# A change to a kernel

A Trainium2 kernel in Tile for eight cores. Each change is traced through the code before it is run; then its result is given, and at the end why.

## The inputs

From the reference program:

~~~python
D_MODEL = 1024
BATCH = 1
SEQ = 256
DEPTH = 2
DEC_BATCH = 1
DEC_SEQ = 512
PAST_LEN = 128
F32 = jnp.float32
NORM_EPS = 1e-6
HEAD_DIM = 64
ROT_DIM = HEAD_DIM // 4
ROPE_THETA = 500000.0
A_PATTERNS = ((128, 1), (512, 4), (2048, 16))
A_GROUPS = len(A_PATTERNS)
A_HEADS = 6
A_WIDTH = A_HEADS * HEAD_DIM
A_QKV = A_GROUPS * A_WIDTH
B_HEADS = 4
B_HEAD_DIM = 128
B_WIDTH = B_HEADS * B_HEAD_DIM
B_CONV = 3
B_CHUNK = 64
C_HEADS = 4
C_QK_DIM = HEAD_DIM
C_V_DIM = 2 * C_QK_DIM
C_QK_WIDTH = C_HEADS * 2 * C_QK_DIM
C_WIDTH = C_HEADS * C_V_DIM
C_QBLK = 128
N_BRANCH = 3
BRANCH_WIDTH = A_WIDTH + B_WIDTH + C_WIDTH
D_FF = -(-8 * D_MODEL // (3 * 256)) * 256
IN_SPLITS = (A_QKV, A_QKV, A_QKV, B_WIDTH, B_WIDTH, B_WIDTH, 4 * B_HEADS,
             C_QK_WIDTH, C_QK_WIDTH, C_WIDTH, N_BRANCH * D_MODEL)
IN_COLS = sum(IN_SPLITS)
IN_OFFSETS = tuple(int(v) for v in np.cumsum(IN_SPLITS)[:-1])
kernel_name = "hybrid_dilated_mlstm_diffattn_encoder"
def setup_float32(seed: int = 0) -> dict:
    key = jax.random.key(0)
    ks = jax.random.split(key, 24)
    def nrm(k, shape, scale):
        return jax.random.normal(k, shape, F32) * scale
    def gain(k, shape):
        return 1.0 + 0.05 * jax.random.normal(k, shape, F32)
    forget_mask = jnp.array([0.0, 1.0, 0.0, 1.0], F32)[None, :, None]
    forget_init = jnp.linspace(3.0, 6.0, B_HEADS, dtype=F32)[None, None, :]
    return {
        "x_prompt": nrm(ks[0], (BATCH, SEQ, D_MODEL), 1.0),
        "x_sample": nrm(ks[1], (DEC_BATCH, DEC_SEQ, D_MODEL), 1.0),
        "norm1_g": gain(ks[2], (DEPTH, D_MODEL)),
        "w_in": nrm(ks[3], (DEPTH, D_MODEL, IN_COLS), D_MODEL ** -0.5),
        "a_qn_g": gain(ks[4], (DEPTH, HEAD_DIM)),
        "a_kn_g": gain(ks[5], (DEPTH, HEAD_DIM)),
        "b_conv_w": nrm(ks[6], (DEPTH, B_CONV, B_WIDTH), B_CONV ** -0.5),
        "b_conv_b": nrm(ks[7], (DEPTH, B_WIDTH), 0.02),
        "b_wq": nrm(ks[8], (DEPTH, B_HEADS, B_HEAD_DIM, B_HEAD_DIM), B_HEAD_DIM ** -0.5),
        "b_wk": nrm(ks[9], (DEPTH, B_HEADS, B_HEAD_DIM, B_HEAD_DIM), B_HEAD_DIM ** -0.5),
        "b_gate_bias": nrm(ks[10], (DEPTH, 4, B_HEADS), 0.1) + forget_mask * forget_init,
        "b_hn_g": gain(ks[11], (DEPTH, B_WIDTH)),
        "c_qn_g": gain(ks[12], (DEPTH, C_QK_DIM)),
        "c_kn_g": gain(ks[13], (DEPTH, C_QK_DIM)),
        "c_lambda": nrm(ks[14], (DEPTH, 4, C_QK_DIM), 0.1),
        "c_hn_g": gain(ks[15], (DEPTH, C_V_DIM)),
        "w_branch": nrm(ks[16], (DEPTH, BRANCH_WIDTH, D_MODEL), B_WIDTH ** -0.5),
        "w_out": nrm(ks[17], (DEPTH, D_MODEL, D_MODEL), D_MODEL ** -0.5),
        "norm2_g": gain(ks[18], (DEPTH, D_MODEL)),
        "w_ffn_in": nrm(ks[19], (DEPTH, D_MODEL, 2 * D_FF), D_MODEL ** -0.5),
        "w_ffn_out": nrm(ks[20], (DEPTH, D_FF, D_MODEL), D_FF ** -0.5),
    }
def setup_float32(seed=0):
    import zlib
    import numpy as np
    out = dict(_drawn_inputs(seed))
    spreads = {}
    factors = {'a_qn_g': 8.0, 'a_kn_g': 8.0}
    for name, (base, spread) in spreads.items():
        noise = np.random.default_rng([zlib.crc32(name.encode()), seed]).standard_normal(out[name].shape)
        drawn = base * np.exp(spread * noise) if base else spread * noise
        out[name] = jnp.asarray(drawn.astype(out[name].dtype))
    for name, factor in factors.items():
        out[name] = (out[name] * factor).astype(out[name].dtype)
    return out
def setup_inputs():
    return {k: jnp.asarray(v).astype(jnp.bfloat16) for k, v in setup_float32(0).items()}
~~~

## The kernel

This version passes the check below. Parts that the changes do not touch are left out, as marked.

~~~python
import math
import ml_dtypes
import numpy as np
import concourse.bass as bass
from concourse import mybir
BF = mybir.dt.bfloat16
HF = mybir.dt.float16
F32 = mybir.dt.float32
AF = mybir.ActivationFunctionType
ALU = mybir.AluOpType
AX = mybir.AxisListType
EPS = 1e-6
NEG = -1e30
DEPTH = 2
SEC_T1, SEC_T2, SEC_T3, SEC_CQ, SEC_CK, SEC_BC, SEC_BO, SEC_VN, SEC_VC = 0, 128, 256, 384, 512, 640, 768, 896, 1232
NW = 1360
CLAMP = 1e18
def input_shard_spec():
    return {}
def _consts():
    c = {}
    i = np.arange(128)
# ... lines 23 to 50 left out
    C = np.ones((64, 768))
    S = np.zeros((64, 768))
# ... lines 53 to 56 left out
    C = np.concatenate([C, C], 0)
    S = np.concatenate([S, S], 0)
# ... lines 59 to 72 left out
    ch = np.concatenate([c[n] for n in half], 1).astype(np.float16)
# ... lines 74 to 91 left out
def kernel(tc, ins, outs):
# ... lines 93 to 103 left out
    with ExitStack() as es:
# ... lines 105 to 107 left out
        sp = es.enter_context(tc.sbuf_pool(name="sp", bufs=1))
        wk = es.enter_context(tc.sbuf_pool(name="wk", bufs=2))
        bw = es.enter_context(tc.sbuf_pool(name="bw", bufs=7))
        f2 = es.enter_context(tc.sbuf_pool(name="f2", bufs=6))
        f3 = es.enter_context(tc.sbuf_pool(name="f3", bufs=3))
# ... lines 113 to 118 left out
        def PR():
            return pr.tile([128, 512], F32, name="prt")
        def PN():
            return pn.tile([128, 512], F32, name="pnt")
        def PA():
            return pa.tile([128, 512], F32, name="pat")
        def PV():
            return pv_.tile([128, 512], F32, name="pvt")
        CH = ((0, 512), (512, 768))
        cb = sp.tile([128, cb_np.shape[1]], BF, name="cb")
        ch = sp.tile([128, ch_np.shape[1]], HF, name="ch")
        cf = sp.tile([128, 512], F32, name="cf")
        ct = sp.tile([128, 2560], BF, name="ct")
        def K(n):
            o, w = coff[n]
            return (ch if n in ("I", "BLK", "ROT", "CT", "ST") else cb)[:, o : o + w]
        identf, trif, trib, onef = cf[:, 0:128], cf[:, 128:256], cf[:, 256:384], cf[:, 384:512]
        xT = sp.tile([128, 2, 8, 48], F32, name="xT")
        XG = sp.tile([128, 8, 768], HF, name="XG")
        XN = sp.tile([128, 8, 768], HF, name="XN")
# ... lines 139 to 144 left out
        rows = sp.tile([32, 128], BF, name="rows")
        rows2 = sp.tile([22, 128], BF, name="rows2")
# ... lines 147 to 159 left out
        grow = sp.tile([128, 2, 16], BF, name="grow")
        lamr = sp.tile([128, 2, 256], BF, name="lamr")
# ... lines 162 to 166 left out
        prm = sp.tile([128, 56], F32, name="prm")
        ps = PA()
        psb = ps.bitcast(BF)
        ibf = sp.tile([54, 54], BF, name="ibf")
        nc.vector.tensor_copy(ibf[:], K("I")[0:54, 0:54])
        nc.tensor.transpose(psb[:, 0:32], rows[0:32, :], ibf[0:32, 0:32])
        nc.vector.tensor_copy(prm[:, 0:32], psb[:, 0:32])
        def n1g(l):
            return prm[:, l * 8 : l * 8 + 8]
        def n2g(l):
            return prm[:, 16 + l * 8 : 24 + l * 8]
        def gcol(l, i):
            return prm[:, 32 + 2 * i + l : 33 + 2 * i + l]
        def bcf(l, i):
            o = (42 + 3 * l + i) if i < 3 else {3: 48, 4: 50, 5: 52, 6: 54}[i] + l
            return prm[:, o : o + 1]
        epsc = sp.tile([128, 4], F32, name="epsc")
        nc.vector.memset(epsc[:, 0:1], EPS)
        nc.vector.memset(epsc[:, 1:2], -math.log(8.0))
        nc.vector.memset(epsc[0:64, 2:3], -math.log(8.0))
        nc.vector.memset(epsc[64:128, 2:3], 0.0)
        nc.vector.memset(epsc[:, 3:4], 0.0)
        eps = epsc[:, 0:1]
        lam = sp.tile([128, 2], F32, name="lam")
        chg = sp.tile([128, 2], F32, name="chg")
        nc.scalar.preload_act_table_set("natural_log_exp_and_others")
        wi = wp.tile([128, 8, NW], BF, name="wi")
        wbq = wp.tile([128, 2, 128], BF, name="wbq")
        rg = es.enter_context(tc.sbuf_pool(name="rg", bufs=7))
        def chunk():
            return rg.tile([128, 4096], BF, name="ring")
        def load_in(l):
            W = ins["w_in"][l].rearrange("(k p) c -> p k c", p=128)
            def ld(dst, off, n, base):
                nc.sync.dma_start(out=wi[:, :, dst : dst + n], in_=W[:, :, bass.ds(base + off, n)])
            def small():
                nc.sync.dma_start(out=wbq[:, 0, :], in_=ins["b_wq"][l, bass.ds(hh, 1), :, :].rearrange("a d e -> (a d) e"))
                nc.sync.dma_start(out=wbq[:, 1, :], in_=ins["b_wk"][l, bass.ds(hh, 1), :, :].rearrange("a d e -> (a d) e"))
# ... lines 205 to 226 left out
        def load_gate(l, hold=None):
            W = ins["w_in"][l].rearrange("(k p) c -> p k c", p=128)
            for j in range(6):
                t = chunk()
                v = t[:].rearrange("p (k c) -> p k c", k=8)
                d = nc.sync.dma_start(out=v, in_=W[:, :, 6544 + j * 512 : 6544 + j * 512 + 512])
                if hold is not None:
                    tc.add_manual_dep(d.ins, hold, mybir.DependencyInfo(mybir.DependencyClass.Sync, mybir.DependencyReason.DATA), reason="hold")
                wts["g", j] = v
        def load_branch(l):
            Wb = ins["w_branch"][l]
            V = Wb[0:384, :].rearrange("(k p) c -> p k c", p=128)
# ... lines 239 to 243 left out
            V = Wb[384:1408, :].rearrange("(k p) c -> p k c", p=128)
# ... lines 245 to 250 left out
        def load_out(l):
            V = ins["w_out"][l].rearrange("(k p) c -> p k c", p=128)
            for j in range(2):
                t = chunk()
                v = t[:].rearrange("p (k c) -> p k c", c=1024)
                nc.sync.dma_start(out=v, in_=V[:, 4 * j : 4 * j + 4, :])
                for h in range(4):
                    wts["o", j * 4 + h] = v[:, h, :]
        def load_ffn(l):
            V = ins["w_ffn_in"][l].rearrange("(k p) c -> p k c", p=128)
# ... lines 261 to 265 left out
            U = ins["w_ffn_out"][l]
# ... lines 267 to 271 left out
        GROUP = [list(range(8))]
        def bcast(out_ap, in_ap, **kw):
            with tc.collective(replica_groups=GROUP, shared_outs=[out_ap], sems=1) as cc:
                (recv,) = cc.sems
                inc = cc.remote_dma_broadcast_einops(out_ap, in_ap, remote_sem=recv, **kw)
                cc.wait_inc(recv, inc, acquire=[out_ap])
        xnT = sp.tile([128, 2, 8, 48], HF, name="xnT")
        xTk = xT[:].rearrange("p h k c -> p k h c")
        XNf = XN[:].rearrange("p k f -> p (k f)")
        pTb = sp.tile([128, 8, 192], BF, name="pTb")
        SO = sp.tile([128, 8, 192], HF, name="SO")
        nc.gpsimd.memset(SO[:], 0.0)
        V0 = sp.tile([128, 6, 128], HF, name="V0")
        V12 = sp.tile([128, 6, 2, 128], HF, name="V12")
        VBC = sp.tile([128, 6, 2, 130], HF, name="VBC")
# ... lines 287 to 289 left out
        cpad = sp.tile([128, 772], HF, name="cpad")
        nc.gpsimd.memset(cpad[:], 0.0)
        nMa = sp.tile([128, 768], BF, name="nMa")
        nMb = sp.tile([128, 768], BF, name="nMb")
        nc.gpsimd.memset(nMa[:], 0.0)
        nc.gpsimd.memset(nMb[:], 0.0)
        q0z = sp.tile([128, 768], HF, name="q0z")
        q1z = sp.tile([128, 768], HF, name="q1z")
        q2z = sp.tile([128, 768], HF, name="q2z")
        k2z = sp.tile([128, 768], HF, name="k2z")
        qCz = sp.tile([128, 2, 384], HF, name="qCz")
# ... lines 301 to 305 left out
        cumz = sp.tile([128, 2, 6], F32, name="cumz")
        nc.gpsimd.memset(cumz[:], 0.0)
        xb = f3.tile([128, 768], F32, name="f3k").bitcast(BF)[0:96, 0:1024]
        def rms_T(gt, h):
            xg = f3.tile([128, 768], F32, name="f3k")[:, 0:384].rearrange("p (k t) -> p k t", k=8)
            ps = PA()
            sq = bw.tile([128, 512], HF, name="bfw").bitcast(BF)[:, 0:384].rearrange("p (k t) -> p k t", k=8)
            nc.scalar.activation(sq, xT[:, h, :, :], AF.Square)
            nc.gpsimd.tensor_tensor(xg, xT[:, h, :, :], gt.unsqueeze(2).to_broadcast([128, 8, 48]), op=ALU.mult)
            for k in range(8):
                lo = nc.tensor.matmul(ps[:, 0:48], K("ONE"), sq[:, k, :], start=(k == 0), stop=(k == 7))
            r = f2.tile([128, 512], F32, name="f2k")[:, 0:48]
            nc.scalar.activation(r, ps[:, 0:48], AF.Ln, scale=1.0 / 1024, bias=eps)
            nc.scalar.activation(r, r, AF.Exp, scale=-0.5)
            for k0 in range(0, 8, 4) if h == 0 else (0,):
                k1 = k0 + 4 if h == 0 else 8
                nc.vector.tensor_tensor(xnT[:, h, k0:k1, :], xg[:, k0:k1, :], r.unsqueeze(1).to_broadcast([128, k1 - k0, 48]), op=ALU.mult)
            return lo
        def keep_warm(n, after, PP=None, src=None):
            if n == 0:
                return after
            with tc.issue_after(after.ins):
                ps = (PP or PV)()
                for _ in range(n):
                    mm_ = nc.tensor.matmul(ps[:, 0 : 512 if src is None else 384], K("IB") if src is None else K("I"), cb[:, 0:512] if src is None else src[:, 0:384], start=True, stop=True)
            return mm_
        def xgh(h):
            return XGf[:, h * 3072 : h * 3072 + 3072].rearrange("p (r f) -> p r f", r=8)
        def ag(h):
            bcast(xgh(h), xnT[:, h, :, :].rearrange("p k t -> p (k t)"), repeat="R p f -> S p R f")
        def sigmoid_from(dst, src, shape, neg_bias=None):
            e = f2.tile([128, 512], F32, name="f2k")
            ev = e[0 : shape[0], 0 : shape[1]]
            if neg_bias is None:
                nc.scalar.activation(ev, src, AF.Exp, scale=-1.0)
            else:
                nc.scalar.activation(ev, src, AF.Exp, scale=-1.0, bias=neg_bias)
            nc.vector.tensor_scalar(ev, ev, CLAMP, None, op0=ALU.min)
            nc.scalar.activation(ev, ev, AF.Ln, bias=1.0)
            return nc.scalar.activation(dst, ev, AF.Exp, scale=-1.0)
        def local_norm():
            g = n1g(0)
            st = wk.tile([128, 6], F32, name="stl")
            xns = {}
            order = (0, 1, 4, 5, 2, 3)
            for it, t in enumerate(order):
                junk = f2.tile([128, 512], F32, name="f2k").bitcast(BF)[:, :]
# ... lines 353 to 356 left out
                if t in (1, 3, 5):
                    ss = st[:, t - 1 : t + 1]
                    nc.scalar.activation(ss, ss, AF.Ln, scale=1.0 / 1024, bias=eps)
                    nc.scalar.activation(ss, ss, AF.Exp, scale=-0.5)
                    for u_ in (t - 1, t):
                        xn = f2.tile([128, 512], F32, name="f2k").bitcast(HF)[:, :]
                        nc.vector.tensor_scalar(xn, xa[:, u_, :], st[:, u_ : u_ + 1], None, op0=ALU.mult)
                        xns[u_] = xn
                    if t == 3:
                        lastp = keep_warm(6, lastp, PA, ch)
                    for k4 in range(2):
                        ps = PR() if k4 == 0 else PN()
                        psb = ps.bitcast(HF)
                        for kk in range(4):
                            for j in range(2):
                                k = k4 * 4 + kk
                                lastp = nc.tensor.transpose(psb[:, kk * 256 + j * 128 : kk * 256 + j * 128 + 128], xns[t - 1 + j][:, k * 128 : k * 128 + 128], K("I"))
                        dst = XN[:, k4 * 4 : k4 * 4 + 4, (t - 1) * 128 : (t + 1) * 128]
                        if k4 == 1:
# ... lines 376 to 380 left out
        def own_xn():
            for t in range(2):
                nc.scalar.activation(xnT[:, t, :, 0:16], XN[:, :, bass.ds(pid * 16 + (512 + t * 128), 16)], AF.Copy)
                nc.scalar.activation(xnT[:, t, :, 16:48], XN[:, :, bass.ds(pid * 32 + t * 256, 32)], AF.Copy)
        for l in range(DEPTH):
            sig = w1.tile([128, 24, 96], HF, name="sig")
            def gates(js, PP):
                for j in js:
                    ps = PP()
                    for mm in range(4):
                        for k in range(8):
                            nc.tensor.matmul(ps[:, mm * 96 : mm * 96 + 96], wts["g", j][:, k, mm * 128 : mm * 128 + 128], xnT[:, :, k, :], start=(k == 0), stop=(k == 7))
                    sigmoid_from(sig[:, j * 4 : j * 4 + 4, :].rearrange("p k t -> p (k t)"), ps[:, 0:384], (128, 384))
# ... lines 394 to 413 left out
            def proj(sec, h):
                ps = PR()
                for k in range(8):
                    nc.tensor.matmul(ps[:, 0:256], wi[:, k, sec : sec + 128], XN[:, k, h * 256 : h * 256 + 256], start=(k == 0), stop=(k == 7))
                for k in range(8):
                    nc.tensor.matmul(ps[:, 256:384], wi[:, k, sec : sec + 128], XN[:, k, 512 + h * 128 : 640 + h * 128], start=(k == 0), stop=(k == 7))
                return ps
            def pieces(h):
                return ((0, 256, h * 256), (256, 384, 512 + h * 128))
            def proj_half(sec):
                ps = PR()
                for k in range(8):
                    nc.tensor.matmul(ps[:, 0:256], wi[:, k, sec : sec + 128], XN[:, k, bass.ds(th * 256, 256)], start=(k == 0), stop=(k == 7))
                for k in range(8):
                    mmi = nc.tensor.matmul(ps[:, 256:384], wi[:, k, sec : sec + 128], XN[:, k, bass.ds(512 + th * 128, 128)], start=(k == 0), stop=(k == 7))
                return [(ps, 0, 384, mmi)]
            def qk_norm(ps, gi, ebias, C, S, pcs, dsts):
                n = 384
                sq = bw.tile([128, 512], HF, name="bfw").bitcast(BF)
                raw = bw.tile([128, 512], HF, name="bfw")
# ... lines 434 to 440 left out
                r = f2.tile([128, 512], F32, name="f2k")
                nc.scalar.activation(r[:, 0:n], sps[:, 0:n], AF.Ln, bias=eps)
                nc.scalar.activation(r[:, 0:n], r[:, 0:n], AF.Exp, scale=-0.5, bias=ebias)
                ta = bw.tile([128, 512], HF, name="bfw")
                tb = bw.tile([128, 512], HF, name="bfw")
# ... lines 446 to 453 left out
            CT_, ST_ = K("CT"), K("ST")
            k01 = w1.tile([128, 768], HF, name="k01")
            kC = w1.tile([128, 768], HF, name="kC")
            def qk(sec, gi, ebias, h, dsts):
                qk_norm(proj(sec, h), gi, ebias, CT_[:, h * 384 : h * 384 + 384], ST_[:, h * 384 : h * 384 + 384], pieces(h), dsts)
            def t1(h):
                qk(SEC_T1, 0, epsc[:, 1:2], h, [(q0z[0:64, :], 0, 64), (q1z[64:128, :], 64, 128)])
            def t2(h):
                qk(SEC_T2, 1, epsc[:, 3:4], h, [(k01[:], 0, 128)])
            def t3(h):
                qk(SEC_T3, 2, epsc[:, 2:3], h, [(q2z[64:128, :], 0, 64), (k2z[64:128, :], 64, 128)])
            def ck(h):
                qk(SEC_CK, 4, epsc[:, 3:4], h, [(kC[:], 0, 128)])
            def bc(h):
                ps = proj(SEC_BC, h)
                nc.vector.tensor_copy(cpad[:, 1 + h * 256 : 257 + h * 256], ps[:, 0:256])
                nc.vector.tensor_copy(cpad[:, 515 + h * 128 : 643 + h * 128], ps[:, 256:384])
            G = w1.tile([128, 6, 16], F32, name="G")
            def vnat(ts):
                for t in ts:
                    ps = PV()
                    for k in range(8):
                        lt = XN[:, k, t * 128 : t * 128 + 128]
                        nc.tensor.matmul(ps[:, 0:336], lt, wi[:, k, SEC_VN : SEC_VN + 336], start=(k == 0), stop=(k == 7))
                    nc.scalar.activation(V0[:, t, 0:64], ps[:, 0:64], AF.Copy)
                    nc.vector.tensor_copy(VBC[:, t, :, 0:128], ps[:, 64:320].rearrange("p (a b) -> p a b", a=2))
                    nc.vector.tensor_tensor(G[:, t, :], ps[:, 320:336], grow[:, l, :], op=ALU.add)
# ... lines 481 to 489 left out
            dg = w1.tile([128, 3, 128], HF, name="dg")
            for j in range(3):
                nc.vector.tensor_scalar(dg[:, j, :], K("I"), bcf(l, j), None, op0=ALU.mult)
            u = w1.tile([128, 768], HF, name="u")
            kB = w1.tile([128, 768], HF, name="kB")
            qB = w1.tile([128, 384], HF, name="qB")
            for a, b in CH:
# ... lines 497 to 501 left out
                su = bw.tile([128, 512], HF, name="bfw")
# ... lines 503 to 512 left out
            gh = w1.tile([128, 6, 4], F32, name="gh")
            nc.vector.tensor_copy(gh[:].unsqueeze(3), G[:].rearrange("p t (j h) -> p t j h", j=4)[:, :, :, bass.ds(hh, 1)])
            fv = gh[:, :, 1:4:2]
            nab = w1.tile([128, 6, 2], F32, name="nab")
# ... lines 517 to 519 left out
            lf = w1.tile([128, 2, 6], F32, name="lf")
# ... lines 521 to 531 left out
            bb = w1.tile([128, 2, 6], F32, name="bb")
            nc.vector.tensor_copy(bb[:], bps[:, 0:12].rearrange("p (d t) -> p d t", d=2))
            aa = w1.tile([128, 2, 6], F32, name="aa")
            nc.vector.tensor_tensor(aa[:], gh[:, :, 0:4:2].rearrange("p t d -> p d t"), bb[:], op=ALU.subtract)
            Ms = []
            for d in range(2):
                M = f3.tile([128, 768], F32, name="f3k")
# ... lines 539 to 547 left out
            mo = w1.tile([128, 3, 2], F32, name="mo")
            for d in range(2):
                for j in range(3):
                    mj = Ms[d][:, bass.ds(th * 256 + j * 128, 128)] if j < 2 else Ms[d][:, bass.ds(th * 128 + 512, 128)]
                    junk = wk.tile([128, 128], F32, name="tmp")
                    nc.vector.scalar_tensor_tensor(junk[:], mj, 1.0, identf, op0=ALU.mult, op1=ALU.mult, accum_out=mo[:, j, d : d + 1])
            emh = w1.tile([128, 3, 2], F32, name="emh")
# ... lines 555 to 564 left out
            CQ_, SQ_ = CT_[:, bass.ds(th * 384, 384)], ST_[:, bass.ds(th * 384, 384)]
            qk_norm(ps, 3, epsc[:, 1:2], CQ_, SQ_, ((0, 384, 0),), [(qCz[0:64, 0, :], 0, 64), (qCz[64:128, 1, :], 64, 128)])
            D = XGf[:, 0:2560].rearrange("p (d f) -> p d f", d=2)
            for d in range(2):
                Xm = t5.tile([128, 1280], F32, name="t5k")
# ... lines 570 to 594 left out
            so = bw.tile([128, 512], HF, name="bfw")[:, 0:384]
            sga = sigmoid_from(so, ps[:, 0:384], (128, 384))
            sog = w1.tile([128, 384], HF, name="sog")
# ... lines 598 to 603 left out
            if l == 0:
                with tc.issue_after(sgi.ins), tc.issue_after(boi.ins), tc.issue_after(sga.ins):
                    for l_ in range(DEPTH):
                            li = 0.8 - 0.6 * math.exp(-0.3 * l_)
                            lpr = wk.tile([128, 2, 64], F32, name="lampr")
                            lv = lamr[:, l_, :].rearrange("p (a b c) -> p a b c", a=2, b=2)
                            nc.vector.tensor_tensor(lpr[:], lv[:, :, 0, :], lv[:, :, 1, :], op=ALU.mult)
                            ss = wk.tile([128, 2], F32, name="lamss")
                            nc.vector.reduce_sum(ss[:], lpr[:], axis=AX.X)
                            nc.scalar.activation(ss[:], ss[:], AF.Exp)
                            nc.vector.tensor_tensor(lam[:, l_ : l_ + 1], ss[:, 0:1], ss[:, 1:2], op=ALU.subtract)
                            nc.vector.tensor_scalar(lam[:, l_ : l_ + 1], lam[:, l_ : l_ + 1], li, None, op0=ALU.add)
                            nc.vector.tensor_scalar(chg[:, l_ : l_ + 1], bcf(l_, 5), 1.0 - li, None, op0=ALU.mult)
                    ps = PV()
                    psb = ps.bitcast(BF)
                    for k in range(8):
                        nc.tensor.transpose(psb[:, k * 96 : k * 96 + 96], xb[:, k * 128 : k * 128 + 128], K("IB")[0:96, 0:96])
                    nc.vector.tensor_copy(xTk, psb[:, 0:768].rearrange("p (k h c) -> p k h c", k=8, h=2))
            if l == 0:
                gates(range(0, 3), PR)
            def cls(tile_, t):
                if t < 4:
                    return tile_[:, t:512:4]
                return tile_[:, 512 + (t - 4) : 768 : 2]
            def nat(tile_, t):
                return tile_[:, t * 128 : t * 128 + 128]
            def window(t):
                lo, hi = (0, 512) if t < 4 else (512, 768)
                a, b = max(lo, t * 128 - 64), min(hi, t * 128 + 192)
                w0 = a - (t * 128 - 64)
                return a, b, w0
            mx = w1.tile([128, 12], BF, name="mx")
# ... lines 636 to 639 left out
                nc.tensor.matmul(ps[:, 0 : b - a], K("IB"), K("MN")[:, w0 : w0 + b - a], start=False, stop=True)
                nc.vector.reduce_max(mx[:, t : t + 1], ps[:, 0 : b - a], axis=AX.X)
                ps = PA()
                nc.tensor.matmul(ps[:, 0:256], K("IB"), K("MS") if t < 4 else K("MP"), start=True, stop=False)
# ... lines 644 to 646 left out
            ncl = bw.tile([128, 512], HF, name="bfw").bitcast(BF)[0:1, :]
# ... lines 648 to 654 left out
                    nc.tensor.transpose(psb[0:1, 512 + o : 512 + o + 128], mx[:, 6 + t : 7 + t], K("IB"))
                    nc.tensor.transpose(psb[0:1, o : o + 128], mx[:, t : t + 1], K("IB"))
# ... lines 657 to 664 left out
            mc = w1.tile([128, 6], BF, name="mc")
# ... lines 666 to 678 left out
                    nc.tensor.transpose(psb[0:1, o : o + 128], mc[:, m * 3 + t : m * 3 + t + 1], K("IB"))
            nc.scalar.activation(nMc[0:1, :], psb[0:1, 0:768], AF.Copy)
            gates(range(3, 6), PV)
            P = D
# ... lines 683 to 690 left out
            hn = w1.tile([128, 3, 128], F32, name="hn")
            hss = w1.tile([128, 3], F32, name="hss")
            dB = wk.tile([128, 3, 2], F32, name="dB")
# ... lines 694 to 707 left out
            for kind, t in work:
# ... lines 709 to 711 left out
                PT = wk.tile([128, 256], HF, name="PT")
# ... lines 713 to 716 left out
                    nc.tensor.matmul(ps[:, 0:n], K("IB"), K("MN")[:, w0 : w0 + n], start=False, stop=False)
# ... lines 718 to 723 left out
                    nc.tensor.matmul(ps[:, 0:256], K("IB"), K("MS") if t < 4 else K("MP"), start=True, stop=False)
# ... lines 725 to 733 left out
            rd = f3.tile([128, 768], F32, name="f3k")[0:64, :]
# ... lines 735 to 749 left out
            for t in range(3):
                pv = pvB[t]
                tmp = wk.tile([128, 128], F32, name="tmp")
# ... lines 753 to 757 left out
            hb = bw.tile([128, 512], HF, name="bfw")[:, 0:384].rearrange("p (t c) -> p t c", t=3)
# ... lines 759 to 765 left out
            PC = XGf[:, 2560:5120].rearrange("p (d f) -> p d f", d=2)
# ... lines 767 to 775 left out
            oc = w1.tile([128, 3, 128], F32, name="oc")
            oss = w1.tile([128, 3], F32, name="oss")
            dC = wk.tile([128, 3, 2], F32, name="dC")
            pvCb = [PN(), PN()]
            pvC = [(b_[:, 0:130], b_[:, 130:260]) for b_ in pvCb] + [(pvCb[0][:, 260:390], pvCb[1][:, 260:390])]
            for t in range(3):
                for d in range(2):
                    sb = range(4) if t < 2 else range(4, 6)
                    for s in sb:
                        a = s * 256 + t * 128 if s < 4 else 1024 + (s - 4) * 128
                        lastc = nc.tensor.matmul(pvC[t][d][:, 0:129], PC[:, d, a : a + 128], VBC[:, s, 1, 0:129], start=(s == sb[0]), stop=(s == sb[-1]))
            for j in range(2):
                nc.vector.reciprocal(dC[:, j, :].unsqueeze(2), pvCb[j][:, 0:260].rearrange("p (d c) -> p d c", d=2)[:, :, 128:129])
                nc.vector.reciprocal(dC[:, 2, j : j + 1], pvCb[j][:, 388:389])
            RO = XN[:, 0:2, :].rearrange("p a (r c) -> p (a r) c", c=192)
            with tc.collective(replica_groups=GROUP, shared_outs=[RO[:, :, 0:144]], sems=1) as cc:
                ia = cc.remote_dma_broadcast_einops(RO[:, :, 0:144], SO[:, :, 0:144], remote_sem=cc.sems[0], rearrange="R p S f -> S p R f")
                cc.wait_inc(cc.sems[0], ia, acquire=[RO[:, :, 0:144]])
            RA = w1.tile([128, 3, 96], HF, name="RA")
            nc.gpsimd.tensor_copy(RA[0:64, :, :], RO[0:64, 0:6:2, 0:96])
            nc.gpsimd.tensor_copy(RA[64:128, :, :], RO[0:64, 1:6:2, 0:96])
            wm = keep_warm(2, lastc)
            with tc.issue_after(wm.ins):
                mT = w1.tile([128, 8, 96], HF, name="mT")
                mixps = {}
                for br in (1, 0):
                    for half in range(2):
                        ps = PR() if br == 1 else PV()
                        for mm in range(4):
                            cs = slice((half * 4 + mm) * 128, (half * 4 + mm) * 128 + 128)
                            if br == 0:
                                ops = [(wts["a", a], RA[:, a, :]) for a in range(3)]
                            else:
                                ops = [(wts["b", (br - 1) * 4 + h], RO[:, 2 * h : 2 * h + 2, 48 + 48 * br : 96 + 48 * br]) for h in range(4)]
                            for j, (w, rh) in enumerate(ops):
                                mmx = nc.tensor.matmul(ps[:, mm * 96 : mm * 96 + 96], w[:, cs], rh, start=(j == 0), stop=(j == len(ops) - 1))
                        mixps[br, half] = ps
            with tc.issue_after(mmx.ins):
                nc.vector.tensor_scalar(dC[:, :, 1], dC[:, :, 1], lam[:, l : l + 1], None, op0=ALU.mult)
                for t in range(3):
                    pvc = pvC[t]
                    tmp = wk.tile([128, 128], F32, name="tmp")
                    nc.scalar.activation(tmp[:], pvc[1][:, 0:128], AF.Copy, scale=dC[:, t, 1:2])
                    nc.vector.scalar_tensor_tensor(oc[:, t, :], pvc[0][:, 0:128], dC[:, t, 0:1], tmp[:], op0=ALU.mult, op1=ALU.subtract)
                    nc.scalar.activation(tmp[:], oc[:, t, :], AF.Square, accum_out=oss[:, t : t + 1])
                nc.scalar.activation(oss[:], oss[:], AF.Ln, scale=1.0 / 128, bias=eps)
                nc.scalar.activation(oss[:], oss[:], AF.Exp, scale=-0.5)
                ob = bw.tile([128, 512], HF, name="bfw")[:, 0:384].rearrange("p (t c) -> p t c", t=3)
                ps = PA()
                psb = ps.bitcast(HF)
                for t in range(3):
                    nc.vector.tensor_scalar(ob[:, t, :], oc[:, t, :], oss[:, t : t + 1], None, op0=ALU.mult)
                    lastt = nc.tensor.transpose(psb[:, t * 128 : t * 128 + 128], ob[:, t, :], K("I"))
                nc.vector.tensor_scalar(SO[:, :, 160:192], psb[:, 0:256].rearrange("p (r c) -> p r c", r=8), chg[:, l : l + 1], None, op0=ALU.mult)
                lastso = nc.vector.tensor_scalar(SO[:, :, 144:160], psb[:, 256:384].rearrange("p (r c) -> p r c", r=8), chg[:, l : l + 1], None, op0=ALU.mult)
            with tc.collective(replica_groups=GROUP, shared_outs=[RO[:, :, 144:192]], sems=1) as cc:
                ic = cc.remote_dma_broadcast_einops(RO[:, :, 144:192], SO[:, :, 144:192], remote_sem=cc.sems[0], rearrange="R p S f -> S p R f")
                cc.wait_inc(cc.sems[0], ic, acquire=[RO[:, :, 144:192]])
            with tc.issue_after(lastso.ins):
                for br in (1, 0):
# ... lines 836 to 881 left out
            def xk(h, k0, k1):
                return xgh(h)[:, :, k0 * 48 : k1 * 48]
            PCS = ((0, 0, 4), (0, 4, 8), (1, 0, 8))
            with tc.collective(replica_groups=GROUP, shared_outs=[xk(*p_) for p_ in PCS], sems=3) as cc:
                incs = [
                    cc.remote_dma_broadcast_einops(xk(*p_), xnT[:, p_[0], p_[1] : p_[2], :].rearrange("p k t -> p (k t)"), remote_sem=cc.sems[i_], repeat="R p f -> S p R f")
                    for i_, p_ in enumerate(PCS)
                ]
                for i_, p_ in enumerate(PCS):
                    cc.wait_inc(cc.sems[i_], incs[i_], acquire=[xk(*p_)])
            hT = t5.tile([128, 3, 768], BF, name="t5k")
            hold = None
            last_layer = l == DEPTH - 1
            for h in range(2):
                for m in range(3):
                    n = 128 if m < 2 else 96
                    pgu = []
                    for gu in range(2):
                        ps = ((PR, PA), (PN, PV))[m % 2][gu]()
                        for k in range(8):
                            if hold is None:
                                with tc.issue_after(wm.ins):
                                    mm = nc.tensor.matmul(ps[0:n, 0:384], wts["f", gu][:, k, m * 128 : m * 128 + n], xgh(h)[:, :, k * 48 : k * 48 + 48], start=True, stop=False)
                                hold = mm.ins.name
                                continue
                            mm = nc.tensor.matmul(ps[0:n, 0:384], wts["f", gu][:, k, m * 128 : m * 128 + n], xgh(h)[:, :, k * 48 : k * 48 + 48], start=(k == 0), stop=(k == 7))
                        pgu.append(ps[0:n, 0:384])
                    e = f2.tile([128, 512], F32, name="f2k")
                    ev = e[0:n, 0:384]
                    nc.scalar.activation(ev, pgu[0], AF.Exp, scale=-1.0)
                    nc.vector.tensor_scalar(ev, ev, CLAMP, None, op0=ALU.min)
                    nc.scalar.activation(ev, ev, AF.Ln, bias=1.0)
                    nc.scalar.activation(ev, ev, AF.Exp, scale=-1.0)
                    nc.vector.tensor_tensor(ev, pgu[0], ev, op=ALU.mult)
                    nc.vector.tensor_tensor(hT[0:n, m, h * 384 : h * 384 + 384], pgu[1], ev, op=ALU.mult)
                if h == 0 and not last_layer:
                    load_gate(l + 1, hold)
                pT = (SO.bitcast(BF)[:], pTb[:])
                rT = [XGf.bitcast(BF)[:, (2 * h + q) * 1536 : (2 * h + q) * 1536 + 1536].rearrange("p (s f) -> p s f", s=8) for q in range(2)]
                if last_layer:
                    xoT = bw.tile([128, 512], HF, name="bfw").bitcast(BF)[:, 0:384].rearrange("p (k t) -> p k t", k=8)
                with tc.collective(replica_groups=GROUP, shared_outs=rT, sems=2) as cc:
                    incs = []
                    for q in range(2):
                        for cq_ in range(4):
                            ct_ = q * 4 + cq_
                            ps = (PR, PA, PN, PV)[ct_ % 4]()
                            for m in range(3):
                                n = 128 if m < 2 else 96
                                nc.tensor.matmul(ps[:, 0:384], wts["f2"][0:n, m, ct_ * 128 : ct_ * 128 + 128], hT[0:n, m, h * 384 : h * 384 + 384], start=(m == 0), stop=(m == 2))
# ... lines 932 to 935 left out
                            else:
                                nc.scalar.activation(dst, src, AF.Copy)
                        incs.append(cc.remote_dma_broadcast_einops(rT[q], pT[q], remote_sem=cc.sems[q], rearrange="R p S f -> S p R f"))
                    for q in range(2):
                        cc.wait_inc(cc.sems[q], incs[q], acquire=[rT[q]])
                        if h == 0:
                            ps = f2.tile([128, 512], F32, name="f2k")
                            nc.vector.reduce_sum(ps[:, 0:192], rT[q].rearrange("p s f -> p f s"), axis=AX.X)
                        else:
                            ps = PR()
                            for r in range(8):
                                nc.tensor.matmul(ps[:, 0:192], K("IB"), rT[q][:, r, :], start=(r == 0), stop=(r == 7))
                        psv = ps[:, 0:192].rearrange("p (k t) -> p k t", k=4)
                        xv = xT[:, h, q * 4 : q * 4 + 4, :]
                        nc.vector.tensor_tensor(xoT[:, q * 4 : q * 4 + 4, :] if last_layer else xv, psv, xv, op=ALU.add)
                if not last_layer:
                    rms_T(n1g(l + 1), h)
                    ag(h)
                else:
                    fins = [chunk()[0:48, :].rearrange("p (r c) -> p r c", c=512) for _ in range(2)]
                    with tc.collective(replica_groups=GROUP, shared_outs=fins, sems=2) as cc:
                        incs = []
                        for q in range(2):
                            ps = PA()
                            psb = ps.bitcast(BF)
                            for kk in range(4):
                                nc.tensor.transpose(psb[0:48, kk * 128 : kk * 128 + 128], xoT[:, q * 4 + kk, :], K("IB"))
                            xo = f2.tile([128, 512], F32, name="f2k").bitcast(BF)[0:48, 0:512]
                            if q == 0:
                                nc.vector.tensor_copy(xo, psb[0:48, 0:512])
                            else:
                                nc.scalar.activation(xo, psb[0:48, 0:512], AF.Copy)
                            incs.append(cc.remote_dma_broadcast_einops(fins[q], xo, remote_sem=cc.sems[q], repeat="R p f -> S p R f"))
                        for q in range(2):
                            cc.wait_inc(cc.sems[q], incs[q], acquire=[fins[q]])
                    for q in range(2):
                        cs = slice(q * 512, q * 512 + 512)
                        nc.sync.dma_start(out=outs[0][0, h * 128 : h * 128 + 128, cs].rearrange("(r j) c -> j r c", r=8), in_=fins[q][0:16, :, :])
                        nc.scalar.dma_start(out=outs[1][0, h * 256 : h * 256 + 256, cs].rearrange("(r j) c -> j r c", r=8), in_=fins[q][16:48, :, :])
~~~

## The check

Each version is built for the chip and then run in the instruction-level simulator with its race detector on. The run must end, and the outputs must be finite and agree with the reference within bounds. A version can fail by a data race, a semaphore race, a deadlock, NaN or inf, wrong values, a read of memory that it has not written, or a refusal by the build. The simulator fills memory that was never written with NaN and refuses most reads of bytes that still belong to an earlier tile. Tile gives a tile its slot at its first write; tiles of one tag take their slots in the order in which the code first writes them, while other ready work may be reordered; a deadlock over slots is found when the kernel is built. The race detector takes semaphore waits and drains, with what follows from them, as order. Queue order serves between TensorE's matmuls and transposes, except in the row-tile case below; on another engine it does not order a compute instruction's write after an earlier compute instruction's read, whatever the distance. It also counts as data races, when nothing orders them, two engines on one PSUM bank and 32-partition quadrant, reads included; two matmuls from different row tiles of one tiling mode into one bank and quadrant; and two Pool instructions in which different Q7 cores both read or both write the same 16 partitions, the cores being counted from each operand's start partition. A wait on an engine's compute instruction covers its earlier compute instructions. Most reads of SBUF or PSUM bytes last written under another tensor's name are refused, padding included.

## Change 1, to the kernel above

~~~diff
--- before.py
+++ after.py
@@ -188,6 +188,7 @@
         nc.vector.memset(epsc[:, 3:4], 0.0)
         eps = epsc[:, 0:1]
         lam = sp.tile([128, 2], F32, name="lam")
+        lamn = sp.tile([128, 2], F32, name="lamn")
         chg = sp.tile([128, 2], F32, name="chg")
         nc.scalar.preload_act_table_set("natural_log_exp_and_others")
         wi = wp.tile([128, 8, NW], BF, name="wi")
@@ -363,7 +364,7 @@
                         nc.vector.tensor_scalar(xn, xa[:, u_, :], st[:, u_ : u_ + 1], None, op0=ALU.mult)
                         xns[u_] = xn
                     if t == 3:
-                        lastp = keep_warm(6, lastp, PA, ch)
+                        lastp = keep_warm(8, lastp, PA, ch)
                     for k4 in range(2):
                         ps = PR() if k4 == 0 else PN()
                         psb = ps.bitcast(HF)
@@ -613,6 +614,7 @@
                             nc.scalar.activation(ss[:], ss[:], AF.Exp)
                             nc.vector.tensor_tensor(lam[:, l_ : l_ + 1], ss[:, 0:1], ss[:, 1:2], op=ALU.subtract)
                             nc.vector.tensor_scalar(lam[:, l_ : l_ + 1], lam[:, l_ : l_ + 1], li, None, op0=ALU.add)
+                            nc.vector.tensor_scalar(lamn[:, l_ : l_ + 1], lam[:, l_ : l_ + 1], -1.0, None, op0=ALU.mult)
                             nc.vector.tensor_scalar(chg[:, l_ : l_ + 1], bcf(l_, 5), 1.0 - li, None, op0=ALU.mult)
                     ps = PV()
                     psb = ps.bitcast(BF)
@@ -777,16 +779,19 @@
             oss = w1.tile([128, 3], F32, name="oss")
             dC = wk.tile([128, 3, 2], F32, name="dC")
             pvCb = [PN(), PN()]
-            pvC = [(b_[:, 0:130], b_[:, 130:260]) for b_ in pvCb] + [(pvCb[0][:, 260:390], pvCb[1][:, 260:390])]
-            for t in range(3):
-                for d in range(2):
+            pvC = [tuple(b_[:, t * 129 : t * 129 + 129] for b_ in pvCb) for t in range(3)]
+            for d in range(2):
+                for t in range(3):
                     sb = range(4) if t < 2 else range(4, 6)
                     for s in sb:
                         a = s * 256 + t * 128 if s < 4 else 1024 + (s - 4) * 128
                         lastc = nc.tensor.matmul(pvC[t][d][:, 0:129], PC[:, d, a : a + 128], VBC[:, s, 1, 0:129], start=(s == sb[0]), stop=(s == sb[-1]))
-            for j in range(2):
-                nc.vector.reciprocal(dC[:, j, :].unsqueeze(2), pvCb[j][:, 0:260].rearrange("p (d c) -> p d c", d=2)[:, :, 128:129])
-                nc.vector.reciprocal(dC[:, 2, j : j + 1], pvCb[j][:, 388:389])
+            nd = [b_[:, 0:387].rearrange("p (t c) -> p t c", t=3)[:, :, 128] for b_ in pvCb]
+            n0s = f2.tile([128, 512], F32, name="f2k")
+            nc.scalar.activation(n0s[:, 0:387], pvCb[0][:, 0:387], AF.Copy)
+            n0v = n0s[:, 0:387].rearrange("p (t c) -> p t c", t=3)
+            nc.vector.reciprocal(dC[:, :, 1], nd[1])
+            nc.vector.scalar_tensor_tensor(dC[:, :, 1], n0v[:, :, 128], lamn[:, l : l + 1], dC[:, :, 1], op0=ALU.mult, op1=ALU.mult)
             RO = XN[:, 0:2, :].rearrange("p a (r c) -> p (a r) c", c=192)
             with tc.collective(replica_groups=GROUP, shared_outs=[RO[:, :, 0:144]], sems=1) as cc:
                 ia = cc.remote_dma_broadcast_einops(RO[:, :, 0:144], SO[:, :, 0:144], remote_sem=cc.sems[0], rearrange="R p S f -> S p R f")
@@ -811,14 +816,14 @@
                                 mmx = nc.tensor.matmul(ps[:, mm * 96 : mm * 96 + 96], w[:, cs], rh, start=(j == 0), stop=(j == len(ops) - 1))
                         mixps[br, half] = ps
             with tc.issue_after(mmx.ins):
-                nc.vector.tensor_scalar(dC[:, :, 1], dC[:, :, 1], lam[:, l : l + 1], None, op0=ALU.mult)
+                sqs = f2.tile([128, 512], F32, name="f2k")
                 for t in range(3):
                     pvc = pvC[t]
-                    tmp = wk.tile([128, 128], F32, name="tmp")
-                    nc.scalar.activation(tmp[:], pvc[1][:, 0:128], AF.Copy, scale=dC[:, t, 1:2])
-                    nc.vector.scalar_tensor_tensor(oc[:, t, :], pvc[0][:, 0:128], dC[:, t, 0:1], tmp[:], op0=ALU.mult, op1=ALU.subtract)
-                    nc.scalar.activation(tmp[:], oc[:, t, :], AF.Square, accum_out=oss[:, t : t + 1])
-                nc.scalar.activation(oss[:], oss[:], AF.Ln, scale=1.0 / 128, bias=eps)
+                    nc.vector.scalar_tensor_tensor(oc[:, t, :], pvc[1][:, 0:128], dC[:, t, 1:2], n0v[:, t, 0:128], op0=ALU.mult, op1=ALU.add)
+                    nc.scalar.activation(sqs[:, t * 128 : t * 128 + 128], oc[:, t, :], AF.Square, accum_out=oss[:, t : t + 1])
+                nc.vector.scalar_tensor_tensor(dC[:, :, 0], n0v[:, :, 128], 128.0 * EPS, n0v[:, :, 128], op0=ALU.mult, op1=ALU.mult)
+                nc.vector.tensor_tensor(oss[:], oss[:], dC[:, :, 0], op=ALU.add)
+                nc.scalar.activation(oss[:], oss[:], AF.Ln, scale=1.0 / 128)
                 nc.scalar.activation(oss[:], oss[:], AF.Exp, scale=-0.5)
                 ob = bw.tile([128, 512], HF, name="bfw")[:, 0:384].rearrange("p (t c) -> p t c", t=3)
                 ps = PA()
@@ -892,6 +897,51 @@
             hT = t5.tile([128, 3, 768], BF, name="t5k")
             hold = None
             last_layer = l == DEPTH - 1
+            rTs = {}
+            def finish(h, rT):
+                if last_layer:
+                    xoT = bw.tile([128, 512], HF, name="bfw").bitcast(BF)[:, 0:384].rearrange("p (k t) -> p k t", k=8)
+                for q in range(2):
+                    if h == 0 and q == 0:
+                        ps = f2.tile([128, 512], F32, name="f2k")
+                        nc.vector.reduce_sum(ps[:, 0:192], rT[q].rearrange("p s f -> p f s"), axis=AX.X)
+                    elif h == 0:
+                        ps = f3.tile([128, 768], F32, name="f3k")
+                        rv = rT[q].rearrange("p s f -> p (s f)")
+                        nc.gpsimd.tensor_tensor(ps[:], rv[:, 0:768], rv[:, 768:1536], op=ALU.add)
+                        nc.gpsimd.tensor_tensor(ps[:, 0:384], ps[:, 0:384], ps[:, 384:768], op=ALU.add)
+                        nc.gpsimd.tensor_tensor(ps[:, 0:192], ps[:, 0:192], ps[:, 192:384], op=ALU.add)
+                    else:
+                        ps = PR()
+                        for r in range(8):
+                            nc.tensor.matmul(ps[:, 0:192], K("IB"), rT[q][:, r, :], start=(r == 0), stop=(r == 7))
+                    psv = ps[:, 0:192].rearrange("p (k t) -> p k t", k=4)
+                    xv = xT[:, h, q * 4 : q * 4 + 4, :]
+                    nc.vector.tensor_tensor(xoT[:, q * 4 : q * 4 + 4, :] if last_layer else xv, psv, xv, op=ALU.add)
+                if not last_layer:
+                    rms_T(n1g(l + 1), h)
+                    ag(h)
+                else:
+                    fins = [chunk()[0:48, :].rearrange("p (r c) -> p r c", c=512) for _ in range(2)]
+                    with tc.collective(replica_groups=GROUP, shared_outs=fins, sems=2) as cc:
+                        incs = []
+                        for q in range(2):
+                            ps = PA()
+                            psb = ps.bitcast(BF)
+                            for kk in range(4):
+                                nc.tensor.transpose(psb[0:48, kk * 128 : kk * 128 + 128], xoT[:, q * 4 + kk, :], K("IB"))
+                            xo = f2.tile([128, 512], F32, name="f2k").bitcast(BF)[0:48, 0:512]
+                            if q == 0:
+                                nc.vector.tensor_copy(xo, psb[0:48, 0:512])
+                            else:
+                                nc.scalar.activation(xo, psb[0:48, 0:512], AF.Copy)
+                            incs.append(cc.remote_dma_broadcast_einops(fins[q], xo, remote_sem=cc.sems[q], repeat="R p f -> S p R f"))
+                        for q in range(2):
+                            cc.wait_inc(cc.sems[q], incs[q], acquire=[fins[q]])
+                    for q in range(2):
+                        cs = slice(q * 512, q * 512 + 512)
+                        nc.sync.dma_start(out=outs[0][0, h * 128 : h * 128 + 128, cs].rearrange("(r j) c -> j r c", r=8), in_=fins[q][0:16, :, :])
+                        nc.scalar.dma_start(out=outs[1][0, h * 256 : h * 256 + 256, cs].rearrange("(r j) c -> j r c", r=8), in_=fins[q][16:48, :, :])
             for h in range(2):
                 for m in range(3):
                     n = 128 if m < 2 else 96
@@ -916,10 +966,12 @@
                     nc.vector.tensor_tensor(hT[0:n, m, h * 384 : h * 384 + 384], pgu[1], ev, op=ALU.mult)
                 if h == 0 and not last_layer:
                     load_gate(l + 1, hold)
+                if h == 1:
+                    with tc.issue_after(mm.ins):
+                        finish(0, rTs[0])
                 pT = (SO.bitcast(BF)[:], pTb[:])
                 rT = [XGf.bitcast(BF)[:, (2 * h + q) * 1536 : (2 * h + q) * 1536 + 1536].rearrange("p (s f) -> p s f", s=8) for q in range(2)]
-                if last_layer:
-                    xoT = bw.tile([128, 512], HF, name="bfw").bitcast(BF)[:, 0:384].rearrange("p (k t) -> p k t", k=8)
+                rTs[h] = rT
                 with tc.collective(replica_groups=GROUP, shared_outs=rT, sems=2) as cc:
                     incs = []
                     for q in range(2):
@@ -938,37 +990,4 @@
                         incs.append(cc.remote_dma_broadcast_einops(rT[q], pT[q], remote_sem=cc.sems[q], rearrange="R p S f -> S p R f"))
                     for q in range(2):
                         cc.wait_inc(cc.sems[q], incs[q], acquire=[rT[q]])
-                        if h == 0:
-                            ps = f2.tile([128, 512], F32, name="f2k")
-                            nc.vector.reduce_sum(ps[:, 0:192], rT[q].rearrange("p s f -> p f s"), axis=AX.X)
-                        else:
-                            ps = PR()
-                            for r in range(8):
-                                nc.tensor.matmul(ps[:, 0:192], K("IB"), rT[q][:, r, :], start=(r == 0), stop=(r == 7))
-                        psv = ps[:, 0:192].rearrange("p (k t) -> p k t", k=4)
-                        xv = xT[:, h, q * 4 : q * 4 + 4, :]
-                        nc.vector.tensor_tensor(xoT[:, q * 4 : q * 4 + 4, :] if last_layer else xv, psv, xv, op=ALU.add)
-                if not last_layer:
-                    rms_T(n1g(l + 1), h)
-                    ag(h)
-                else:
-                    fins = [chunk()[0:48, :].rearrange("p (r c) -> p r c", c=512) for _ in range(2)]
-                    with tc.collective(replica_groups=GROUP, shared_outs=fins, sems=2) as cc:
-                        incs = []
-                        for q in range(2):
-                            ps = PA()
-                            psb = ps.bitcast(BF)
-                            for kk in range(4):
-                                nc.tensor.transpose(psb[0:48, kk * 128 : kk * 128 + 128], xoT[:, q * 4 + kk, :], K("IB"))
-                            xo = f2.tile([128, 512], F32, name="f2k").bitcast(BF)[0:48, 0:512]
-                            if q == 0:
-                                nc.vector.tensor_copy(xo, psb[0:48, 0:512])
-                            else:
-                                nc.scalar.activation(xo, psb[0:48, 0:512], AF.Copy)
-                            incs.append(cc.remote_dma_broadcast_einops(fins[q], xo, remote_sem=cc.sems[q], repeat="R p f -> S p R f"))
-                        for q in range(2):
-                            cc.wait_inc(cc.sems[q], incs[q], acquire=[fins[q]])
-                    for q in range(2):
-                        cs = slice(q * 512, q * 512 + 512)
-                        nc.sync.dma_start(out=outs[0][0, h * 128 : h * 128 + 128, cs].rearrange("(r j) c -> j r c", r=8), in_=fins[q][0:16, :, :])
-                        nc.scalar.dma_start(out=outs[1][0, h * 256 : h * 256 + 256, cs].rearrange("(r j) c -> j r c", r=8), in_=fins[q][16:48, :, :])
+            finish(1, rTs[1])
~~~

### Trace

1. Hunks in order.
 - `lamn`: a new `sp` tile, [128, 2] F32.
 - `keep_warm` goes from 6 to 8 matmuls into one PA tile.
 - One DVE op writes `lamn` from `lam`.
 - `pvC`: the layout becomes bank d, columns t*129. The loop becomes d-major, and `n0s` (tag f2k) plus `dC[:, :, 1]` arithmetic replace the reciprocals.
 - Head norm: `sqs` (f2k), and `oc`, `oss`, `dC[:, :, 0]` rewritten.
 - `finish(h, rT)`: holds the old reduce, norm, gather and output code, with a Pool tree for h=0, q=1 (tag f3k).
 - The h loop: `finish(0, rTs[0])` moves behind the h=1 FFN-in matmuls, and `finish(1, rTs[1])` follows the loop.

2. `lamn`. Who writes it before its first read? Both columns are written in the `if l == 0` block for l_ = 0 and 1, directly from `lam`. The first read is the new `scalar_tensor_tensor` after the C matmuls, later in the code and on the same name, so Tile records the RAW dependency. `lam` is f32 [128,1] per slice and -1.0 is an immediate. The tile costs 8 bytes per partition before padding.

3. `keep_warm(8, lastp, PA, ch)`. All eight write `ps[:, 0:384]` with start and stop, on TensorE alone, and nobody reads the result. `src[:, 0:384]` and `K("I")` both lie in `ch`, the HF tile already used this way.

4. PSUM groups. Bank d holds t=0 at 0:129, t=1 at 129:258, t=2 at 258:387, or 1548 of 2048 bytes. First trip d=0, t=0: s=0 start, s=3 stop. Middle trip d=0, t=2: s=4 start, s=5 stop. Last trip d=1, t=2, s=5. Does the start at t=1 damage t=0? The Trainium skill's PSUM page says that first_mm clears bits over the bank, not data, and each group has ended before the next starts in its bank. Nothing accumulates into a closed group, so its sum stays.
 `a` for t=2, s=5 is 1024+128 = 1152, ending at 1280, the width of one d in `PC`.

5. The readers. `n0s[:, 0:387]` is an ACT copy of bank 0, all 387 columns of which are written. The reciprocal on DVE reads bank 1 at columns 128, 257, 386. Could ACT and PE or DVE meet in a bank? The two live PN tiles are separate banks. ACT reads bank 0 after its last matmul and DVE reads bank 1 after its own; Tile's same-bank tracking provides those waits. `lastc` is still the last matmul, d=1, t=2.

6. `dC[:, :, 1]`: first 1/n1, then n0 * (-lam) * (1/n1). Shapes are [128,3] throughout. `n0v[:, :, 128]` is f32 in SBUF, written by ACT. The in-place second input has the same access pattern as the output. Both instructions are on DVE, with a Tile dependency between them.

7. Is the result the same number? `oc` = pv1 * (-lam n0/n1) + pv0 = n0 * (pv0/n0 - lam pv1/n1), so n0 times the old value. The sum of squares grows by n0², and `dC[:, :, 0]` = 128 EPS n0² is added. Then Ln with scale 1/128 and Exp(-0.5) give 1/(n0 sqrt(ms + EPS)), and the product cancels n0 since n0 is a sum of exponentials. The old eps bias is thus replaced exactly, in f32. Could Ln see zero or inf? The old code took 1/n0, so n0 is nonzero there; n0 comes from at most 512 HF probabilities, whose squares stay well inside f32 at ordinary size. `dC[:, :, 0]`, formerly a reciprocal, is now written before `tensor_tensor` reads it, and no remaining printed line reads the old one.

8. Operands. `scalar_tensor_tensor(oc, pvc[1] (PSUM), dC, n0v (SBUF))` has one PSUM tensor. All operands start at partition 0, so the two-quadrant case does not arise. `sqs` is only an ACT output; `oss` takes the accumulator.

9. Slots in f2k (6). `n0s` is held through the RO collective until the `dC[:, :, 0]` op. Between its write and `sqs` no printed line takes another f2k tile, so two slots are live. Does any later f2k writer have to precede the release? The `n0v` readers depend on matmuls and `mmx`, not on later f2k tiles. No cycle follows.

10. `finish(0)` operands. `rTs[0]` is XGf elements 0:3072, the same bytes as `xgh(0)`. The h=1 matmuls read `xgh(1)`, 3072:6144, which the h=0 collective does not touch. `ag(0)` writes 0:3072 again, after the DVE and Pool reads in code order; being a shared output of a collective, it carries the WAR dependency and the peer handshake as before. `rT` for h=1 covers 3072:6144, behind the h=1 matmuls. Did removed waits matter? The block contained `wait_inc` for q=0 with its reduce, then q=1. Both waits remain, each with its acquire, and the reads follow.

11. Collective order. Old: rT(0), ag(0) or fins(0), rT(1), ag(1) or fins(1). New: the same sequence, identical on all cores. `pT` is overwritten for h=1 after the h=0 sends in either version, and the printed code keeps those reads in the tracked collective.

12. `issue_after(mm.ins)`: `mm` is the h=1, m=2, gu=1, k=7 matmul. Only TensorE instructions get the edge: the `rms_T` matmuls, or the output transposes. Can that matmul wait for `finish(0)`? It needs `xgh(1)` from the PCS collective, a weight chunk, and PSUM tiles freed by the h=0 FFN-out copies into `pT`. None come from `finish(0)`. The PA tile of `rms_T` is first written after the h=1 gate tiles and before the FFN-out tiles, matching TensorE's order.

13. Pool tree. `rv[:, 0:768]` is s=0..3, `rv[:, 768:1536]` s=4..7; then 384+384, then 192+192. The total is all eight s for each of 192 columns. Output is f32, inputs bf16 then f32, all SBUF. Do the Q7 cores cross? Every operand starts at partition 0 with 128 partitions, so core k keeps 16k..16k+15. RAW between successive ops passes through the tile `ps`, which Tile tracks. The final DVE add reads `ps[:, 0:192]`, written whole.

14. Remaining tags. f3k (3): `ps`, then `xg` in `rms_T`; at most two live from here. bfw (7): one `xoT` or `sq` at a time, `xoT` then covering all 8 k. Ring: `fins(0)` is still first written after load_gate or weights and before `fins(1)`; FFN-in chunks are now read before `fins(0)` instead of after, which only loosens slots. load_ffn is partly left out, so the ring count is not formed. `xT` for h=0 and `xnT[:, 0]` are written before `ag(0)` and the next layer.

15. No fault was found. The riskiest access is the remote write of `ag(0)` over the bytes of `rTs[0]`, now read by Pool as well as DVE; it is closed by `bcast`'s `shared_outs=[out_ap]` behind those tracked reads. The residual doubt is slot pressure and scheduling around left-out lines. The forecast is that the version passes.

Verdict before the run: it passes the check (chance of passing: 82 in 100).

### Result

The version passed the check.

## Why change 1 passed

A near version read memory that it had not written, or went out of bounds:

~~~text
concourse.bass_interp.WorkerFailure: Worker process crashed during simulation: 1 (exit code 1), 2 (exit code 1), 3 (exit code 1), 4 (exit code 1), 5 (exit code 1), 6 (exit code 1), 7 (exit code 1), 8 (exit code 1)
Worker 1 raised RuntimeError: Attempt to read data for psum tensor pnt_1627 (id: 112) accessed memory that's potentially conflicting with
- pnt_1612 (line 122, id: 110)
(The other workers' errors are in this exception's `raised`, and on stderr.)
~~~

From that version to this one:

~~~diff
--- before.py
+++ after.py
@@ -780,5 +780,5 @@
             dC = wk.tile([128, 3, 2], F32, name="dC")
             pvCb = [PN(), PN()]
-            pvC = [tuple(b_[:, t * 130 : t * 130 + 130] for b_ in pvCb) for t in range(3)]
+            pvC = [tuple(b_[:, t * 129 : t * 129 + 129] for b_ in pvCb) for t in range(3)]
             for d in range(2):
                 for t in range(3):
@@ -787,8 +787,8 @@
                         a = s * 256 + t * 128 if s < 4 else 1024 + (s - 4) * 128
                         lastc = nc.tensor.matmul(pvC[t][d][:, 0:129], PC[:, d, a : a + 128], VBC[:, s, 1, 0:129], start=(s == sb[0]), stop=(s == sb[-1]))
-            nd = [b_[:, 0:390].rearrange("p (t c) -> p t c", t=3)[:, :, 128] for b_ in pvCb]
+            nd = [b_[:, 0:387].rearrange("p (t c) -> p t c", t=3)[:, :, 128] for b_ in pvCb]
             n0s = f2.tile([128, 512], F32, name="f2k")
-            nc.scalar.activation(n0s[:, 0:390], pvCb[0][:, 0:390], AF.Copy)
-            n0v = n0s[:, 0:390].rearrange("p (t c) -> p t c", t=3)
+            nc.scalar.activation(n0s[:, 0:387], pvCb[0][:, 0:387], AF.Copy)
+            n0v = n0s[:, 0:387].rearrange("p (t c) -> p t c", t=3)
             nc.vector.reciprocal(dC[:, :, 1], nd[1])
             nc.vector.scalar_tensor_tensor(dC[:, :, 1], n0v[:, :, 128], lamn[:, l : l + 1], dC[:, :, 1], op0=ALU.mult, op1=ALU.mult)
~~~

The easiest place to break was the wide copy `nc.scalar.activation(n0s[:, 0:387], pvCb[0][:, 0:387], AF.Copy)`. It reads a contiguous range of a reused PN bank, while each matmul writes only `pvC[t][d][:, 0:129]`. With `b_[:, t * 129 : t * 129 + 129]` the three groups fill 0:129, 129:258 and 258:387, so all 387 copied columns were written under this tile's name. The check's stated rule decides: most reads of bytes last written under another tensor's name are refused, padding included.

The near version spaced the groups by 130 and copied 0:390. Columns 129, 259 and 389 were then written by no matmul and still belonged to an earlier tile of the PN pool. Its message fits: reading psum tensor `pnt_1627` met `pnt_1612`. The message does not name the instruction. The copy is the reader: of the reads that the repair alters, it alone covers the gap columns. The near version's `nd` view takes only index 128 of each 130 columns, and `pvc[1][:, 0:128]` stays inside its group, all of which the matmuls did write. The kernel before the change also took columns 128 and 258 past the unwritten column 129 with a strided view, and passed. No consumer used the gap columns: `n0v` is read at 0:128 and 128 only.

The moved `finish(0, rTs[0])` is safe too: its buffers stay in each `acquire=[rT[q]]`, so its local reads wait for the counts, and the collectives keep their order.

On a chip. No chip run of this version is shown, and a pass in the simulator leaves that open.

The trace in hindsight. The forecast was right. One part of step 9 is false: `issue_after(mmx.ins)` gives an edge only to TensorE instructions, as step 12 says of the other block, so the `n0v` readers, which are on VectorE, do not depend on `mmx`. Its finding of no cycle stands without that. Step 5 decided it with "all 387 columns of which are written" (3 × 129), backed by step 4's column ranges; it closes the near version's fault, though the last step ranked `ag(0)` as riskier. The pass settles the doubts about f2k, f3k and ring slots and about the new place of `finish(0)`, for the build and simulator only. Step 7's "n0 is a sum of exponentials" leaned on left-out lines that fill `PC` and column 128 of `VBC`; step 14 said that the ring count could not be formed.

To carry over. When several small PSUM reads become one wide copy, check that the matmuls write every column of the copied range: a group stride wider than the matmul's output leaves gap columns that belong to an earlier tile of the pool.
